# A change to a kernel

A Trainium2 kernel in raw Bass. Each change is traced through the code before it is run; then its result is given, and at the end why.

## The inputs

From the reference program:

~~~python
D_MODEL = 1024
BATCH = 1
SEQ = 512
DEPTH = 1
CHUNK = 64
EPS = 1e-6
A_HEADS = 8
A_HEAD_DIM = 64
A_WIDTH = A_HEADS * A_HEAD_DIM
A_LEFT_CHUNKS = 8
A_MAX_REL = 128
B_HEADS = 8
B_KEY_DIM = 64
B_VAL_DIM = 64
B_KWIDTH = B_HEADS * B_KEY_DIM
B_VWIDTH = B_HEADS * B_VAL_DIM
C_HEADS = 8
C_Q_RANK = 256
C_KV_RANK = 128
C_NOPE = 64
C_ROPE = 32
C_V = 64
C_WIDTH = C_HEADS * C_V
C_QBLOCK = 128
ROPE_BASE = 10000.0
N_BRANCH = 3
BRANCH_WIDTH = 512
D_FF = 4 * D_MODEL
IN_SPLIT_SIZES = (A_WIDTH, A_WIDTH, A_WIDTH,
                  B_KWIDTH, B_KWIDTH, B_VWIDTH, B_VWIDTH,
                  C_Q_RANK, C_KV_RANK, C_ROPE,
                  N_BRANCH * D_MODEL)
IN_COLS = sum(IN_SPLIT_SIZES)
DEPTH_2 = 2
HEAD_DIM = 64
N_FOX_HEADS = D_MODEL // (2 * HEAD_DIM)
N_RET_HEADS = D_MODEL // (2 * HEAD_DIM)
FOX_WIDTH = N_FOX_HEADS * HEAD_DIM
RET_WIDTH = N_RET_HEADS * HEAD_DIM
MIX_WIDTH = FOX_WIDTH + RET_WIDTH
D_FF_2 = -(-8 * D_MODEL // (3 * 128)) * 128
CONV_WIDTH = 3
def setup_inputs(seed=0):
    out = dict(first_inputs(seed))
    for name, value in second_inputs(seed + 1).items():
        if name != "x":
            out[name + "_2"] = value
    return out
def setup_inputs(seed=0):
    import zlib
    import numpy as np
    out = dict(_drawn_inputs(seed))
    spreads = {}
    factors = {'rel_bias': 8.766,
     'mla_q_norm_g': 7.885,
     'mla_kv_norm_g': 6.112,
     'forget_bias_2': 25.696,
     'conv_b_2': 8.0,
     'ple_norm_w_2': 5.489,
     'hgrn_norm_g': 6.527}
    for name, (base, spread) in spreads.items():
        noise = np.random.default_rng([zlib.crc32(name.encode()), seed]).standard_normal(out[name].shape)
        drawn = base * np.exp(spread * noise) if base else spread * noise
        out[name] = __import__('jax').numpy.asarray(drawn.astype(out[name].dtype))
    for name, factor in factors.items():
        out[name] = (out[name] * factor).astype(out[name].dtype)
    return out
~~~

## The kernel

This version passes the check below. Parts that the changes do not touch are left out, as marked.

~~~python
import numpy as np
import concourse.bass as bass
from concourse import mybir
F32 = mybir.dt.float32
F32R = mybir.dt.float32r
U32 = mybir.dt.uint32
I32 = mybir.dt.int32
ALU = mybir.AluOpType
ACT = mybir.ActivationFunctionType
AX = mybir.AxisListType
P = 128
T = 512
D = 1024
KD = D // P
TT = T // P
HEADS = 8
PAIRS = HEADS // 2
# ... lines 18 to 28 left out
QH = NOPE + ROPE
MASKED = -1.0e30
LEVELS = (0, 256, 128, 64, 32, 16, 8, 4, 2, 1)
LOOK = 2
N_A, N_B, N_C, N_UP, N_MERGE, N_O, N_FF = 0, 12, 28, 32, 36, 84, 92
N_BLOCK1 = N_FF + 64
O_FL, O_F, O_R, O_O = 0, 1, 13, 29
O_FFN = (37, 61, 85)
O_GATE, O_PLE = 105, 113
PER_LAYER = 116
# ... lines 39 to 49 left out
def build(nc, dram, out):
# ... lines 51 to 64 left out
    wa = sb("wa", [P, 8, T])
    wb = sb("wb", [P, 8, T])
    wv = sb("wv", [P, TT, T])
    qcur = sb("qcur", [P, 2, T])
    kcur = sb("kcur", [P, 2, T])
    vcur = sb("vcur", [P, TT, P])
    probs = sb("probs", [P, 2, T])
    probs_t = sb("probs_t", [P, 2, T])
    tab = sb("tab", [P, 2, T])
# ... lines 74 to 77 left out
    rstd = sb("rstd", [P, T])
# ... lines 79 to 83 left out
    merged_hi = alias("merged_hi", "wa", [P, KD, T], F32R)
    merged_lo = alias("merged_lo", "wb", [P, KD, T], F32R)
    positions = alias("positions", "vcur", [P, T], I32)
# ... lines 87 to 95 left out
    augq, augk = wb[0:2, 0:2, :], wb[0:2, 2:4, :]
    padded = alias("padded", "tab", [P, T + 2])
    acc = nc.alloc_psum_tensor("acc", [P, 4, T], F32)
    sc = nc.alloc_psum_tensor("sc", [P, 2, T], F32)
# ... lines 100 to 105 stand in the diff
        first = PARAMS[name][0]
        if isinstance(i, int):
            return params[0:rows, first + i:first + i + 1]
        return params[0:rows, bass.ds(i + first, 1)]
    sems, starts = {}, {}
    def S(name, start=0):
        if name not in sems:
            sems[name] = nc.alloc_semaphore(name)
            if start:
                starts[name] = start
        assert starts.get(name, 0) == start, name
        return sems[name]
# ... lines 118 to 121 left out
    lo_done = S("lo_done", 2)
    gemm_done = S("gemm_done", 4)
    acc_free = S("acc_free", 4)
    def high_free(n):
        return n + 1
    def settle(eng):
        eng.sem_inc(passed, 1)
    def panel_done(n):
        return n + 5
    block = nc.Block()
    with block as blk:
# ... lines 133 to 167 left out
        def _(pe):
# ... lines 169 to 174 left out
            def tile_products(dst, slot, unit, width, k_tiles, src, base=0, ready=None, part=None):
                for k in part or range(k_tiles):
                    if ready:
                        pe.wait_ge(ready[0], ready[1] + (k + 1))
                    cut = slice(unit + k * width, unit + (k + 1) * width)
                    last = products(dst, (w_hi[:, slot, cut], w_lo[:, slot, cut]),
                                    (src[0][:, base + k, :], src[1][:, base + k, :]), k == 0, k == k_tiles - 1)
                return last
            act_in, y_in, merged_in = (act_hi, act_lo), (y_hi, y_lo), (merged_hi, merged_lo)
            def gemm(layer, first, count, k_tiles, src, ready=None):
                def one(n, slot, ready):
                    pe.wait_ge(lo_done, n + 3)
                    pe.wait_ge(acc_free, n + 1)
                    tile_products(acc[:, slot, :], slot, 0, P, k_tiles, src, 0, ready).then_inc(gemm_done, 1)
                fours = count // 4 if count >= 8 else 0
                if fours:
                    with pe.Fori(0, fours) as i:
                        for j in range(4):
                            one(layer + i * 4 + (first + j), (first + j) % 4, ready if j == 0 else None)
                for j in range(4 * fours, count):
                    one(layer + (first + j), (first + j) % 4, ready if j == 0 else None)
# ... lines 196 to 240 left out
            def guest_panels(n0, slot0):
                def half(u):
                    n, slot = n0 + u // 2, (slot0 + u // 2) % 4
                    if u % 2 == 0:
                        pe.wait_ge(lo_done, n + 3)
                        pe.wait_ge(acc_free, n + 1)
                        tile_products(acc[:, slot, :], slot, 0, P, KD, act_in, part=range(0, 4))
                    else:
                        tile_products(acc[:, slot, :], slot, 0, P, KD, act_in, part=range(4, KD)).then_inc(gemm_done, 1)
                return half
# ... lines 251 to 263 left out
            def scores_c(u):
                hh, qt, kw = head_scores(u, True)
                return add_mask(u, qt, "mask")
            def scores_f(u):
# ... lines 268 to 271 left out
            def linear_outputs(name, pair, piece):
                pe.wait_ge(S(name + "_st", 1), pair + 2)
                pe.wait_ge(S(name + "_ofree", 1), pair + 1)
                for hh in range(2):
                    rows = slice(HD * hh, HD * hh + HD)
                    for it in range(TT):
                        for jt in range(it + 1):
# ... lines 279 to 287 stand in the diff
                pe.wait_ge(S("a_bias"), p * 16 + 16)
                softmax_pair(p, scores_a, p, guest_panels(p * 4 + N_B, N_B))
            pe.wait_ge(acc_free, N_C + 4)
# ... lines 291 to 296 left out
            with pe.Fori(0, PAIRS) as p:
                pe.wait_ge(S("b_stage"), p + 1)
                pe.wait_ge(S("b_ofree", 1), p + 1)
                transpose_values("b", p, po)
                for v, half in enumerate(LEVELS):
                    if v:
                        pe.wait_ge(S("b_x"), p * 9 + v)
                    for hh in range(2):
# ... lines 305 to 317 left out
                        else:
                            cuts = [(tab[rows, v % 2, t * P:(t + 1) * P], tab[rows, v % 2, t * P:(t + 1) * P], P)
                                    for t in range(TT)]
                        for t, (keys, queries, w) in enumerate(cuts):
# ... lines 322 to 330 stand in the diff
                    last = nc.tensor.matmul(sc[:, first // 2, :], c["ones"], wb[:, k, :],
                                            start=k == first, stop=k == first + count - 1)
                last.then_inc(S("c_sum"), 1)
            pe.wait_ge(S("c_rotin"), 1)
            nc.tensor.matmul(po[:, :], c["rope"], wv[:, 3, :], start=True, stop=True).then_inc(S("c_rot"), 1)
            pe.wait_ge(S("cn_split"), 3)
            for q in range(2):
                n, slot = N_UP + q, (N_UP + q) % 4
                pe.wait_ge(lo_done, n + 3)
                pe.wait_ge(acc_free, n + 4)
                for h in range(4):
                    last = tile_products(acc[0:QH, h, :], slot, h * 2 * QH, QH, 2, y_in, 8)
                last.then_inc(gemm_done, 1)
            n, slot = N_UP + 2, (N_UP + 2) % 4
            pe.wait_ge(lo_done, n + 3)
            pe.wait_ge(acc_free, n + 4)
            for h in range(4):
                last = tile_products(acc[:, h, :], slot, h * P, P, 1, y_in, 10)
            last.then_inc(gemm_done, 1)
            n, slot = N_UP + 3, (N_UP + 3) % 4
            pe.wait_ge(lo_done, n + 3)
            pe.wait_ge(acc_free, n + 4)
            for t in range(TT):
                cut = slice(t * P, (t + 1) * P)
                last = products(acc[:, t, :], (y_hi[:, 10, cut], y_lo[:, 10, cut]),
                                (w_hi[:, slot, 0:512], w_lo[:, slot, 0:512]), True, True)
            last.then_inc(gemm_done, 1)
            for h in range(HEADS):
                pe.wait_ge(S("c_rotin"), 2 + h // 4)
                pe.wait_ge(S("c_rotused"), 1 + h)
# ... lines 361 to 379 stand in the diff
            with pe.Fori(0, 4) as i:
                gemm(i * 16, N_FF, 8, KD, act_in, (S("norm_split"), 8))
                gemm(i * 16, N_FF + 8, 8, KD, y_in, (S("g_split"), i * 8))
            norm(2)
            pe.wait_ge(S("const_loaded"), 64)
            with pe.Fori(0, LAYERS) as l:
                layer = l * PER_LAYER
                normed_gemm(layer, N_BLOCK1 + O_FL, 13, l * 3 + 3, l * 3 + 2)
                with pe.Fori(0, PAIRS) as p:
# ... lines 389 to 404 stand in the diff
                        hh, jt = divmod(u, 4)
                        rows = slice(HD * hh, HD * hh + HD)
                        pe.wait_ge(S("r_sfree", 4), pair * 8 + (u + 1))
                        nc.tensor.matmul(lev_bank[u % 4][:, 0:T - jt * P], kcur[rows, 0, jt * P:(jt + 1) * P],
                                         qcur[rows, 0, jt * P:T], start=True, stop=True).then_inc(S("r_s"), 1)
# ... lines 410 to 417 stand in the diff
                done = 0
                for ch, tiles in enumerate(CHUNKS2):
                    first = N_BLOCK1 + O_FFN[ch]
                    if ch == 0:
                        normed_gemm(layer, first, 2 * tiles, l * 3 + 4, l * 3 + 3)
# ... lines 423 to 428 left out
                for q in range(3):
                    n, slot = layer + (N_BLOCK1 + O_PLE + q), (O_PLE + q) % 4
                    pe.wait_ge(lo_done, n + 3)
                    pe.wait_ge(acc_free, n + 4)
                    for m in range(3 if q < 2 else 2):
                        last = tile_products(acc[:, m, :], slot, m * 2 * P, P, 2, y_in, 8)
                    last.then_inc(gemm_done, 1)
            norm(9)
        @blk.scalar
        def _(act):
# ... lines 439 to 443 left out
            def high(half, full, number):
                act.wait_ge(raw_loaded[number % 2], (half + number // 2) * 16 + 16)
                act.wait_ge(gemm_done, high_free(full + number))
                nc.scalar.copy(w_hi[:, number % 4, :], raw[:, number % 2, :]).then_inc(hi_done, 1)
            def split_ahead(half, full, first, count, body=None):
                fours = count // 4 if count >= 8 else 0
                if fours:
                    with act.Fori(0, fours) as i:
                        for j in range(4):
                            high(half + i * 2, full + i * 4, first + LOOK + j)
                            if body:
                                body(i * 4 + j, j % 2)
                for j in range(4 * fours, count):
                    high(half, full, first + LOOK + j)
                    if body:
                        body(j, j % 2)
            def high_of_tile(name, k, dst, src):
                act.wait_ge(S(name + "_h"), k + 1)
                nc.scalar.copy(dst, src).then_inc(S(name + "_hi"), 1)
            def factor(dst, src, scale, eps):
                nc.scalar.activation(dst, src, ACT.Ln, bias=par(eps), scale=scale)
                act.drain()
                return nc.scalar.activation(dst, dst, ACT.Exp, scale=-0.5)
            def norm_tile(r, k, odd, split=None, gains=None, i0=0):
# ... lines 468 to 473 left out
                if split is not None:
                    nc.scalar.activation(act_hi[:, k, :], x[:, k, :], ACT.Copy,
                                         scale=par(gains, i0 + k)).then_inc(S("norm_hi"), 1)
                act.wait_ge(S("norm_added", 2), r * 8 + k + 1)
                settle(act)
                nc.scalar.activation(probs_t[:, odd, :], x[:, k, :], ACT.Square).then_inc(S("norm_sq"), 1)
            def norm_factor(r):
                act.wait_ge(S("norm_sum"), r + 1)
                factor(rstd[:, :], sc[:, 0, :], 1.0 / D, "eps").then_inc(S("norm_rstd"), 1)
            def norm(r, split=None, gains=None, i0=0):
# ... lines 484 to 490 stand in the diff
                    act.wait_ge(S("soft_max"), unit0 + (u + 1))
                    act.wait_ge(S("soft_t", 2), unit0 + (u + 1))
                    nc.scalar.activation(probs[:, u % 2, 0:kw], sc[:, u % 2, 0:kw], ACT.Exp, bias=neg_max[u % 2],
                                         accum_out=prob_sum[u % 2]).then_inc(S("soft_exp", 2), 1)
                def copy_t(u):
                    kw = (u % 4 + 1) * P
                    act.wait_ge(S("soft_t", 2), unit0 + (u + 3))
                    act.wait_ge(S("soft_pv", 2), unit0 + (u + 1))
                    nc.scalar.copy(probs_t[:, u % 2, 0:kw], pt[:, 0:kw]).then_inc(S("soft_tcopy", 1), 1)
# ... lines 500 to 507 stand in the diff
                        work(u)
            def in_place(func, ready, done, k, tile, **kw):
                act.wait_ge(S(ready), k + 1)
                settle(act)
                nc.scalar.activation(tile, tile, func, **kw).then_inc(S(done), 1)
# ... lines 513 to 518 left out
            with act.Fori(0, PAIRS) as p:
                act.dma_start(tab[:, :, :], dram["bias"][p]).then_inc(S("a_bias"), 16)
                def gates_b(u):
                    tmp = decay_tmp[:, :]
                    if u == 5:
                        act.wait_ge(S("b_z"), p + 1)
                        settle(act)
                        nc.scalar.activation(wa[:, p + 4, :], wb[:, p, :], ACT.Sigmoid, scale=-1.0).then_inc(S("b_key"), 1)
                        nc.scalar.activation(tmp, tmp, ACT.Exp)
                        act.drain()
                        nc.scalar.activation(tmp, tmp, ACT.Ln, bias=par("one")).then_inc(S("b_softplus"), 1)
                    if u == 8:
                        in_place(ACT.Exp, "b_neglog", "b_inv", p, tmp)
                        in_place(ACT.Ln, "b_mixed", "b_mixedlog", p, tmp)
                        in_place(ACT.Silu, "b_g", "b_gsilu", p, wb[:, p + 4, :])
                        nc.scalar.activation(wa[:, p, :], wa[:, p, :], ACT.Silu).then_inc(S("b_qsilu"), 1)
                softmax_pair(p, lambda j: high(p * 2, p * 4, N_B + LOOK + j), gates_b)
            with act.Fori(0, PAIRS) as p:
# ... lines 537 to 554 stand in the diff
            for k in range(3):
                high_of_tile("cn", k, y_hi[:, 8 + k, :], wb[:, k, :])
            for k in range(2):
# ... lines 558 to 571 stand in the diff
                with act.Fori(0, 2) as ii:
                    for j in range(4):
                        high(i * 8 + ii * 2, i * 16 + ii * 4, N_FF + LOOK + j)
                        high_of_tile("g", i * 8 + ii * 4 + j, y_hi[:, ii * 4 + j, :], probs[:, 0, :])
                split_ahead(i * 8, i * 16, N_FF + 8, 8)
            act.dma_start(consts[:, 4:6, :], dram["consts2"]).then_inc(S("const_loaded"), 16)
            norm(2)
            with act.Fori(0, LAYERS) as l:
# ... lines 580 to 585 left out
                act.drain()
                nc.scalar.activation(fl, fl, ACT.Ln, bias=par("one", rows=8)).then_inc(S("f_softplus"), 1)
                act.wait_ge(S("f_cum"), l + 1)
# ... lines 589 to 594 stand in the diff
                    act.dma_start(wb[0:1, 0:2, :], cum_dram[0:1, bass.ds(p * 2, 2), :]).then_inc(S("f_aug"), 16)
                    act.dma_start(wb[1:2, 2:4, :], cum_dram[1:2, bass.ds(p * 2, 2), :]).then_inc(S("f_aug"), 16)
                    def gates_r(u):
# ... lines 598 to 612 stand in the diff
                act.dma_start(wv[:, 0:2, :], dram["p"][l]).then_inc(S("e_loaded"), 16)
                done = 0
                for ch, count in enumerate(CHUNKS2):
                    first = N_BLOCK1 + O_FFN[ch]
                    with act.Fori(0, count // 2) as i:
                        for j in range(4):
                            high(half + i * 2, full + i * 4, first + LOOK + j)
                            if j % 2:
                                act.wait_ge(S("h_conv"), l * FT2 + i * 2 + (done + j // 2 + 1))
# ... lines 622 to 630 left out
                for k in range(2):
                    nc.scalar.copy(y_hi[:, 8 + k, :], wv[:, k, :]).then_inc(S("e_hi"), 1)
# ... lines 633 to 641 left out
        def _(dve):
# ... lines 643 to 653 left out
            def evacuate(layer, first, count, dst_of, signal=None):
                def one(n, slot, i):
                    dve.wait_ge(gemm_done, panel_done(n))
                    v.tensor_tensor(dst_of(i), acc[:, slot, :], rstd[:, :], ALU.mult).then_inc(acc_free, 1)
                    if signal:
                        dve.drain().then_inc(S(signal), 1)
                each(layer, first, count, one)
# ... lines 661 to 672 left out
            def low_of_tile(name, k, src, hi, lo):
                dve.wait_ge(S(name + "_hi"), k + 1)
                v.tensor_tensor(lo, src, hi, ALU.subtract).then_inc(S(name + "_split"), 1)
                dve.drain()
# ... lines 677 to 695 left out
            def split_here(src, tile, done):
                v.tensor_copy(y_hi[:, tile, :], src)
                dve.drain()
                v.tensor_tensor(y_lo[:, tile, :], src, y_hi[:, tile, :], ALU.subtract).then_inc(S(done), 1)
            def stage(name, p, scale=1.0):
                v.tensor_scalar(qcur[:, 0, :], wa[:, p, :], scale, None, ALU.mult)
                v.tensor_copy(kcur[:, 0, :], wa[:, p + 4, :])
                v.tensor_copy(vstage, wv[:, p, :])
                dve.drain().then_inc(S(name + "_stage"), 1)
# ... lines 705 to 707 left out
            def guest(n, slot, dst, signal=None):
                dve.wait_ge(gemm_done, panel_done(n))
                v.tensor_tensor(dst, acc[:, slot, :], rstd[:, :], ALU.mult).then_inc(acc_free, 1)
                dve.drain()
                if signal:
                    dve.nop().then_inc(S(signal), 1)
            def softmax_pair(pair, tile, values=None, work=None):
                unit0 = pair * 8
                def row_max(u):
                    kw = (u % 4 + 1) * P
                    dve.wait_ge(S("soft_s"), unit0 + (u + 1))
                    v.tensor_reduce(neg_max[u % 2], sc[:, u % 2, 0:kw], AX.X, ALU.max,
                                    negate=True).then_inc(S("soft_max"), 1)
                def normalise(u):
                    kw = (u % 4 + 1) * P
                    dve.wait_ge(S("soft_exp", 2), unit0 + (u + 3))
                    v.reciprocal(inv_sum[u % 2], prob_sum[u % 2])
                    dve.drain()
                    v.tensor_scalar(probs[:, u % 2, 0:kw], probs[:, u % 2, 0:kw], inv_sum[u % 2], None,
                                    ALU.mult).then_inc(S("soft_p"), 1)
                for u in range(9):
                    if u < 8:
                        row_max(u)
                    if u == 0 and values is not None:
                        copy_values("soft", values, po[:, :])
                    if u:
                        normalise(u - 1)
                    if work:
                        work(u)
                dve.wait_ge(S("soft_pv", 2), unit0 + 10)
                v.tensor_copy(y_hi[:, tile, :], po[:, :])
                dve.drain()
                v.tensor_tensor(y_lo[:, tile, :], po[:, :], y_hi[:, tile, :], ALU.subtract)
                dve.drain().then_inc(S("soft_ofree", 1), 1)
                dve.nop().then_inc(S("soft_y"), 1)
# ... lines 743 to 799 left out
            with dve.Fori(0, PAIRS) as p:
# ... lines 801 to 824 left out
                def collect(n):
                    h = LEVELS[n]
                    for hh in range(2):
# ... lines 828 to 831 left out
                        if h == 0:
                            ident = c["ident"].rearrange("p (o i) -> p o i", o=1).broadcast_to([P, TT, P])
                            last = v.tensor_tensor(s_diag[:, hh, :, :], tiles, ident, ALU.mult)
                        elif h == 256:
                            last = v.tensor_copy(s_256[:, hh, :, :], bank.rearrange("p (t i) -> p t i", i=256))
                        elif h == 128:
                            last = v.tensor_copy(s_128[:, hh, :, :], tiles[:, 0:2, :])
                        else:
                            mask = masks[:, n - 3, :].bitcast(mybir.dt.uint32).rearrange("p (o i) -> p o i", o=1)
                            last = v.copy_predicated(s_diag[:, hh, :, :], mask.broadcast_to([P, TT, P]), tiles)
                        last.then_inc(S("b_sfree", 4), 1)
# ... lines 843 to 846 left out
                        exponents(n + 1)
                    decayed(n)
                    collect(n - 1)
# ... lines 850 to 862 stand in the diff
            c2 = float(np.round((two_pi - c1) * 2 ** 22) / 2 ** 22)
            c3 = two_pi - c1 - c2
            magic = 1.5 * 2 ** 23
            ang, turn = probs_t[:, 0, :], probs_t[:, 1, :]
            dve.wait_ge(S("pos_loaded"), 16)
# ... lines 868 to 879 left out
            v.tensor_scalar(tab[:, 0, :], ang, pi, -pi, ALU.min, ALU.max).then_inc(S("c_angle"), 1)
            v.tensor_scalar(ang, ang, 0.5 * np.pi, None, ALU.add)
            dve.drain()
            v.tensor_scalar(turn, ang, np.pi, -two_pi, ALU.is_gt, ALU.mult)
            dve.drain()
            v.tensor_tensor(ang, ang, turn, ALU.add)
# ... lines 886 to 892 stand in the diff
                gain = par("q_g", k) if k < 2 else par("kv_g")
                v.scalar_tensor_tensor(wb[:, k, :], wv[:, k, :], gain, probs[:, k // 2, :],
                                       ALU.mult, ALU.mult).then_inc(S("cn_h"), 1)
                low_of_tile("cn", k, wb[:, k, :], y_hi[:, 8 + k, :], y_lo[:, 8 + k, :])
# ... lines 897 to 903 left out
            for q in range(2):
                dve.wait_ge(gemm_done, panel_done(N_UP + q))
                v.tensor_copy(wa[0:QH, 4 * q:4 * q + 4, :], acc[0:QH, :, :]).then_inc(acc_free, 1)
                dve.drain().then_inc(S("c_rotin"), 1)
            dve.wait_ge(gemm_done, panel_done(N_UP + 2))
            by_pair = wb[0:HD, :, :].rearrange("p (h two) t -> p h two t", two=2)
            v.tensor_copy(by_pair[:, :, 0, :], acc[0:HD, :, :])
            v.tensor_copy(by_pair[:, :, 1, :], acc[HD:P, :, :]).then_inc(acc_free, 1)
            dve.wait_ge(gemm_done, panel_done(N_UP + 3))
            v.tensor_copy(wv[:, :, :], acc[:, :, :]).then_inc(acc_free, 1)
            for h in range(HEADS):
                dve.wait_ge(S("c_rot"), 2 + h)
                rotate(wa[0:QH, h, :], QH, sin[0:QH], cos[0:QH]).then_inc(S("c_rotused"), 1)
            dve.drain()
            with dve.Fori(0, PAIRS) as p:
                for b in range(2):
                    v.tensor_scalar(qcur[0:QH, b, :], wa[0:QH, p * 2 + b, :], QH ** -0.5, None, ALU.mult)
# ... lines 921 to 947 stand in the diff
                def relu_squared(n, slot, j):
                    dve.wait_ge(gemm_done, panel_done(n))
                    v.scalar_tensor_tensor(probs[:, 1, :], acc[:, slot, :], 0.0, rstd[:, :],
                                           ALU.max, ALU.mult).then_inc(acc_free, 1)
                    dve.drain()
                    v.tensor_tensor(probs[:, 0, :], probs[:, 1, :], probs[:, 1, :], ALU.mult).then_inc(S("g_h"), 1)
# ... lines 954 to 963 left out
            with dve.Fori(0, LAYERS) as l:
                layer = l * PER_LAYER
                norm(l * 3 + 3, l * 3 + 2, "attn_w", l * KD)
                dve.wait_ge(S("norm_rstd"), l * 3 + 4)
                dve.wait_ge(gemm_done, panel_done(layer + (N_BLOCK1 + O_FL)))
                fz, ft, fneg, fone = (wb[0:8, i, :] for i in (5, 6, 7, 4))
                v.tensor_tensor(fz, acc[0:8, O_FL % 4, :], rstd[0:8, :], ALU.mult).then_inc(acc_free, 1)
# ... lines 971 to 976 left out
                v.scalar_tensor_tensor(fz, fz, 0.0, ft, ALU.min, ALU.subtract)
                dve.drain()
                v.tensor_tensor_scan(ft, fone, fz, 0.0, ALU.mult, ALU.add)
                dve.drain()
# ... lines 981 to 1010 stand in the diff
                        hh, jt = divmod(u, 4)
                        w = T - jt * P
                        dve.wait_ge(S("r_s"), pair * 8 + (u + 1))
                        v.tensor_tensor(s_ret[hh][:, s_off[jt]:s_off[jt] + w], lev_bank[u % 4][:, 0:w],
# ... lines 1015 to 1031 stand in the diff
                v.memset(padded[:, 0:2], 0.0)
                done = 0
                for ch, tiles in enumerate(CHUNKS2):
                    first = N_BLOCK1 + O_FFN[ch]
                    with dve.Fori(0, tiles // 2) as i:
                        for j in range(2):
                            n = layer + i * 4 + (first + 2 * j)
                            slot = (first + 2 * j) % 4
# ... lines 1040 to 1042 left out
                            dve.wait_ge(gemm_done, panel_done(n))
                            v.tensor_tensor(padded[:, 2:T + 2], acc[:, slot, :], rstd[:, :], ALU.mult).then_inc(acc_free, 1)
# ... lines 1045 to 1071 left out
                for q in range(3):
                    dve.wait_ge(gemm_done, panel_done(layer + (N_BLOCK1 + O_PLE + q)))
                    w = 3 if q < 2 else 2
                    gate = wa[:, 3 * q:3 * q + w, :]
# ... lines 1076 to 1098 left out
def constant_arrays():
# ... lines 1100 to 1120 left out
    rotary = np.stack([np.sin(ang.astype(np.float64)), np.cos(ang.astype(np.float64))], 1).astype(np.float32)
# ... lines 1122 to 1130 left out
def feature_panels(w, width=P):
    k, m = w.shape[0] // P, w.shape[1] // width
    return w.reshape(k, P, m, width).transpose(2, 1, 0, 3).reshape(m, P, k * width)
def in_turns(*parts):
    return np.stack(parts, 1).reshape(-1, *parts[0].shape[1:])
# ... lines 1136 to 1139 left out
def lay_out(a):
    arrays, inv_freq = constant_arrays()
# ... lines 1142 to 1144 left out
    aq, ak, av, bq, bf, bi, bg, cq, ckv, ckr, gates = (w[:, s[i]:s[i + 1]] for i in range(11))
    cat = np.concatenate
    fp = feature_panels
    arrays["w_in1"] = cat([fp(aq), fp(ak), fp(av), in_turns(fp(bq), fp(bf), fp(bi), fp(bg)), fp(cq), fp(ckv),
                           fp(padded_columns(ckr, NOPE))])
# ... lines 1150 to 1158 stand in the diff
    layers = {n: [] for n in SEGMENTS2}
    for l in range(LAYERS):
        w = f(a["w_in_2"])[l]
# ... lines 1162 to 1164 left out
        both = np.stack([feature_panels(up[:, :FF2]), feature_panels(up[:, FF2:])], 1)
# ... lines 1166 to 1203 left out
def program(nc, arrays):
    dram = {}
    for n, v in arrays.items():
        dram[n] = nc.dram_tensor("in_" + n, v.shape, mybir.dt.from_np(v.dtype), kind="ExternalInput").ap()
# ... lines 1208 to 1220 left out
    arrays = lay_out(inputs)
# ... lines 1222 to 1225 left out
~~~

## The check

Each version is built for the chip and then run in the instruction-level simulator with its race detector on. The run must end, and the outputs must be finite and agree with the reference within bounds. A version can fail by a data race, a semaphore race, a deadlock, NaN or inf, wrong values, a read of memory that it has not written, or a refusal by the build. The simulator fills memory that was never written with NaN and refuses most reads of bytes that still belong to an earlier tile.

## Change 1, to the kernel above

~~~diff
--- before.py
+++ after.py
@@ -100,6 +100,8 @@
     po = nc.alloc_psum_tensor("po", [P, T], F32)
     pt = nc.alloc_psum_tensor("pt", [P, T], F32)
     vstage = qcur[:, 1, :]
+    mean_bank = [po[:, :], pt[:, :], sc[:, 0, :], sc[:, 1, :]]
+    b_stat = [qcur[:, 0, :], qcur[:, 1, :], kcur[:, 0, :], kcur[:, 1, :]]
     lev_bank = [sc[:, 0, :], sc[:, 1, :], acc[:, 0, :], acc[:, 1, :]]
     cum_dram = nc.dram_tensor("cum_dram", (2, HEADS, T), F32).ap()
     def par(name, i=0, rows=P):
@@ -279,9 +281,9 @@
                             last = nc.tensor.matmul(po[rows, it * P:(it + 1) * P], vcur[:, jt, rows],
                                                     piece(hh, jt, it), start=jt == 0, stop=jt == it)
                 last.then_inc(S(name + "_pv"), 1)
-            def head_mean(ready, done, r, src):
-                pe.wait_ge(S(ready), r + 1)
-                nc.tensor.matmul(pt[:, :], c["head_mean"], src, start=True, stop=True).then_inc(S(done), 1)
+            def head_mean(ready, count, done, p, src):
+                pe.wait_ge(S(ready), count)
+                nc.tensor.matmul(mean_bank[p], c["head_mean"], src, start=True, stop=True).then_inc(S(done), 1)
             normed_gemm(0, N_A, 12, 0, 0)
             with pe.Fori(0, PAIRS) as p:
                 pe.wait_ge(S("soft_stage"), p + 1)
@@ -322,9 +324,11 @@
                             last = nc.tensor.matmul(bank[:, t * w:(t + 1) * w], keys, queries, start=True, stop=True)
                         last.then_inc(S("b_s"), 1)
                 linear_outputs("b", p, hgrn_piece)
-                head_mean("b_sq", "b_mean", p, kcur[:, 1, :])
             pe.wait_ge(S("b_ofree", 1), PAIRS + 1)
-            gemm(0, N_C, 4, KD, act_in)
+            for p in range(PAIRS):
+                gemm(0, N_C + p, 1, KD, act_in)
+                head_mean("b_sq", p + 1, "b_mean", p, b_stat[p])
+            pe.wait_ge(S("b_rstd"), PAIRS)
             for first, count in ((0, 2), (2, 1)):
                 for k in range(first, first + count):
                     pe.wait_ge(S("c_sq"), k + 1)
@@ -361,19 +365,29 @@
                 nc.tensor.matmul(po[0:QH, :], consts[0:QH, CONSTS.index("rope"), 0:QH], wa[0:QH, h, :],
                                  start=True, stop=True).then_inc(S("c_rot"), 1)
             pe.wait_ge(S("c_rotused"), 1 + HEADS)
+            pe.wait_ge(S("b_y"), PAIRS)
             with pe.Fori(0, PAIRS) as p:
+                def merge_ab(u):
+                    n, slot = p * 8 + (N_MERGE + u), (N_MERGE + u) % 4
+                    pe.wait_ge(lo_done, n + 3)
+                    pe.wait_ge(acc_free, n + 1)
+                    if u % 2 == 0:
+                        last = tile_products(acc[:, slot, :], slot, 0, P, KD, act_in)
+                    else:
+                        last = tile_products(acc[:, slot, :], slot, 0, P, 4, y_in, 4 * (u // 2 % 2))
+                    last.then_inc(gemm_done, 1)
                 pe.wait_ge(S("soft_stage"), p + 5)
-                softmax_pair(p + 4, scores_c)
+                softmax_pair(p + 4, scores_c, guest=merge_ab)
             pe.wait_ge(S("soft_y"), 2 * PAIRS)
             with pe.Fori(0, 4) as i:
-                for j in range(12):
-                    n, slot = i * 12 + (N_MERGE + j), (N_MERGE + j) % 4
+                for j in range(4):
+                    n, slot = i * 4 + (N_MERGE + 32 + j), (N_MERGE + j) % 4
                     pe.wait_ge(lo_done, n + 3)
                     pe.wait_ge(acc_free, n + 1)
                     if j % 2 == 0:
                         last = tile_products(acc[:, slot, :], slot, 0, P, KD, act_in)
                     else:
-                        last = tile_products(acc[:, slot, :], slot, 0, P, 4, y_in, 4 * (j // 2 % 3))
+                        last = tile_products(acc[:, slot, :], slot, 0, P, 4, y_in, 8)
                     last.then_inc(gemm_done, 1)
             gemm(0, N_O, 8, KD, merged_in, (S("m_split"), 0))
             norm(1)
@@ -389,16 +403,19 @@
                     pair = l * 4 + p
                     pe.wait_ge(S("soft_stage"), pair + 9)
                     pe.wait_ge(S("f_aug"), pair * 32 + 32)
-                    softmax_pair(pair + 8, scores_f, pair + 4,
-                                 guest_panels(layer + p * 4 + (N_BLOCK1 + O_R), O_R))
+                    halves_r = guest_panels(layer + p * 4 + (N_BLOCK1 + O_R), O_R)
+                    def guest_r(u):
+                        halves_r(u)
+                        if u in (4, 6):
+                            j = u // 2 - 2
+                            pe.wait_ge(S("r_qk"), pair * 2 + (j + 1))
+                            nc.tensor.matmul(acc[:, (O_R + j) % 4, :], c["rope"], wa[:, p + 4 * j, :],
+                                             start=True, stop=True).then_inc(S("r_rot"), 1)
+                    softmax_pair(pair + 8, scores_f, pair + 4, guest_r)
                 pe.wait_ge(acc_free, layer + (N_BLOCK1 + O_O + 4))
-                pe.wait_ge(S("soft_ofree", 1), l * 4 + 13)
                 settle(pe)
                 with pe.Fori(0, PAIRS) as p:
                     pair = l * 4 + p
-                    pe.wait_ge(S("r_ofree", 1), pair + 1)
-                    nc.tensor.matmul(po[:, :], c["rope"], wa[:, p, :], start=True, stop=True).then_inc(S("r_rot"), 1)
-                    nc.tensor.matmul(pt[:, :], c["rope"], wa[:, p + 4, :], start=True, stop=True).then_inc(S("r_rot"), 1)
                     pe.wait_ge(S("r_stage"), pair + 1)
                     transpose_values("r", pair, acc[:, 2, :])
                     for u in range(8):
@@ -410,8 +427,12 @@
                     linear_outputs("r", pair,
                                    lambda hh, jt, it: s_ret[hh][:, s_off[jt] + (it - jt) * P:
                                                                 s_off[jt] + (it - jt + 1) * P])
-                    head_mean("r_o", "r_mean", pair, probs[:, 0, :])
-                    head_mean("r_sq", "r_var", pair, probs_t[:, 0, :])
+                pe.wait_ge(S("r_ofree", 1), l * 4 + 5)
+                settle(pe)
+                for p in range(PAIRS):
+                    head_mean("r_o", l * 4 + (p + 1), "r_mean", p, wa[:, p, :])
+                for p in range(PAIRS):
+                    head_mean("r_sq", l * 4 + (p + 1), "r_var", p, wb[:, p, :])
                 pe.wait_ge(S("r_y"), l * 4 + 4)
                 settle(pe)
                 gemm(layer, N_BLOCK1 + O_O, 8, KD, y_in)
@@ -484,7 +505,7 @@
                 for k in range(KD):
                     norm_tile(r, k, k % 2, split, gains, i0)
                 norm_factor(r)
-            def softmax_pair(pair, guest=None, work=None):
+            def softmax_pair(pair, guest=None, work=None, every=2):
                 unit0 = pair * 8
                 def expo(u):
                     kw = (u % 4 + 1) * P
@@ -500,8 +521,8 @@
                 for u in range(9):
                     if u < 8:
                         expo(u)
-                        if guest and u % 2 == 0:
-                            guest(u // 2)
+                        if guest and u % every == 0:
+                            guest(u // every)
                     if u >= 1:
                         copy_t(u - 1)
                     if work:
@@ -537,18 +558,18 @@
                 for v in range(1, len(LEVELS)):
                     e = kcur[:, 1, :] if v % 2 else qcur[:, 1, :]
                     in_place(ACT.Exp, "b_d", "b_e", p * 9 + (v - 1), e)
-                act.wait_ge(S("b_pv"), p + 1)
-                act.wait_ge(S("b_st", 1), p + 2)
-                nc.scalar.activation(kcur[:, 1, :], po[:, :], ACT.Square).then_inc(S("b_sq"), 1)
+            act.wait_ge(S("b_ofree", 1), PAIRS + 1)
+            act.dma_start(positions[:, :], dram["positions"].partition_broadcast(P)).then_inc(S("pos_loaded"), 16)
+            for p in range(PAIRS):
+                nc.scalar.activation(b_stat[p], wa[:, p, :], ACT.Square).then_inc(S("b_sq"), 1)
+            for p in range(PAIRS):
+                high(0, 0, N_C + LOOK + p)
                 act.wait_ge(S("b_mean"), p + 1)
-                factor(qcur[:, 1, :], pt[:, :], 1.0, "eps").then_inc(S("b_rstd"), 1)
-            act.dma_start(positions[:, :], dram["positions"].partition_broadcast(P)).then_inc(S("pos_loaded"), 16)
-            split_ahead(0, 0, N_C, 4)
+                factor(b_stat[p], mean_bank[p], 1.0, "eps").then_inc(S("b_rstd"), 1)
             act.wait_ge(S("c_raw"), 3)
             for k in range(3):
                 nc.scalar.activation(wb[:, k, :], wv[:, k, :], ACT.Square).then_inc(S("c_sq"), 1)
             act.wait_ge(S("c_sum"), 1)
-            act.wait_ge(S("b_ofree", 1), PAIRS + 1)
             factor(probs[:, 0, :], sc[:, 0, :], 1.0 / QR, "eps").then_inc(S("c_rstd"), 1)
             act.wait_ge(S("c_sum"), 2)
             factor(probs[:, 1, :], sc[:, 1, :], 1.0 / KVR, "eps").then_inc(S("c_rstd"), 1)
@@ -558,14 +579,17 @@
                 in_place(ACT.Sin, "c_angle", "c_sincos", k, tab[:, k, :])
             split_ahead(0, 0, N_UP, 4)
             with act.Fori(0, PAIRS) as p:
-                softmax_pair(p + 4)
+                def gate_ab(u):
+                    if u % 2:
+                        in_place(ACT.Sigmoid, "m_z", "m_gate", p * 4 + u // 2, tab[:, 0, :])
+                softmax_pair(p + 4, lambda j: high(p * 4, p * 8, N_MERGE + LOOK + j), gate_ab, 1)
             with act.Fori(0, 4) as i:
-                for j in range(12):
-                    high(i * 6, i * 12, N_MERGE + LOOK + j)
+                for j in range(4):
+                    high(i * 2, i * 4, N_MERGE + 32 + LOOK + j)
                     if j % 2 == 0:
-                        in_place(ACT.Sigmoid, "m_z", "m_gate", i * 6 + j // 2, probs[:, j // 2 % 2, :])
-                    if j % 6 == 5:
-                        high_of_tile("m", i * 2 + j // 6, merged_hi[:, i * 2 + j // 6, :], probs_t[:, 1, :])
+                        in_place(ACT.Sigmoid, "m_z", "m_gate", i * 2 + (16 + j // 2), probs[:, j // 2 % 2, :])
+                    else:
+                        high_of_tile("m", i * 2 + j // 2, merged_hi[:, i * 2 + j // 2, :], probs_t[:, 1, :])
             split_ahead(0, 0, N_O, 8, lambda k, odd: norm_tile(1, k, odd, 1, "ffn_g"))
             norm_factor(1)
             with act.Fori(0, 4) as i:
@@ -589,6 +613,7 @@
                 act.dma_start(cum_dram[0], wb[0:8, 6, :]).then_inc(S("cum_stored"), 16)
                 act.dma_start(cum_dram[1], wb[0:8, 7, :]).then_inc(S("cum_stored"), 16)
                 split_ahead(half, full, N_BLOCK1 + O_F, 12)
+                act.dma_start(tab[:, :, :], dram["rotary"]).then_inc(S("rotary_loaded"), 16)
                 act.wait_ge(S("cum_stored"), l * 32 + 32)
                 with act.Fori(0, PAIRS) as p:
                     pair = l * 4 + p
@@ -598,15 +623,18 @@
                         if u == 8:
                             in_place(ACT.Silu, "r_g", "r_gsilu", pair, wb[:, p + 4, :])
                     softmax_pair(pair + 8, lambda j: high(half + p * 2, full + p * 4, N_BLOCK1 + O_R + LOOK + j), gates_r)
-                act.dma_start(wb[:, 0:2, :], dram["rotary"]).then_inc(S("rotary_loaded"), 16)
+                act.wait_ge(S("r_rotused"), l * 8 + 8)
+                settle(act)
                 with act.Fori(0, PAIRS) as p:
                     pair = l * 4 + p
                     act.wait_ge(S("r_st", 1), pair + 1)
                     act.dma_start(tab[:, :, :], dram["decay"][p]).then_inc(S("decay_loaded"), 16)
-                    act.wait_ge(S("r_d"), pair + 1)
-                    nc.scalar.activation(probs_t[:, 0, :], probs[:, 0, :], ACT.Square).then_inc(S("r_sq"), 1)
-                    act.wait_ge(S("r_var"), pair + 1)
-                    factor(probs[:, 1, :], pt[:, :], 1.0, "gn_eps").then_inc(S("r_rstd"), 1)
+                for p in range(PAIRS):
+                    act.wait_ge(S("r_d"), l * 4 + (p + 1))
+                    nc.scalar.activation(wb[:, p, :], wa[:, p, :], ACT.Square).then_inc(S("r_sq"), 1)
+                for p in range(PAIRS):
+                    act.wait_ge(S("r_var"), l * 4 + (p + 1))
+                    factor(wb[:, p, :], mean_bank[p], 1.0, "gn_eps").then_inc(S("r_rstd"), 1)
                 split_ahead(half, full, N_BLOCK1 + O_O, 8,
                             lambda k, odd: norm_tile(l * 3 + 4, k, odd, l * 3 + 3, "ffn_w", l * KD))
                 norm_factor(l * 3 + 4)
@@ -850,13 +878,9 @@
                 dve.drain()
                 collect(len(LEVELS) - 1)
                 dve.drain().then_inc(S("b_st", 1), 1)
-                dve.wait_ge(S("b_rstd"), p + 1)
-                t = probs_t[:, 1, :]
-                v.scalar_tensor_tensor(t, po[:, :], par("hgrn_g"), qcur[:, 1, :], ALU.mult, ALU.mult)
-                dve.drain()
-                v.tensor_tensor(t, t, wb[:, p + 4, :], ALU.mult)
-                dve.drain()
-                split_here(t, p + 4, "b_y")
+                dve.wait_ge(S("b_pv"), p + 1)
+                settle(dve)
+                v.tensor_copy(wa[:, p, :], po[:, :])
                 dve.drain().then_inc(S("b_ofree", 1), 1)
             two_pi = 2.0 * np.pi
             c1 = 6.28125
@@ -886,7 +910,16 @@
             dve.drain()
             v.tensor_scalar(tab[:, 1, :], ang, pi, -pi, ALU.min, ALU.max).then_inc(S("c_angle"), 1)
             sin, cos = tab[:, 0, :], tab[:, 1, :]
-            evacuate(0, N_C, 4, lambda i: wv[:, i, :], "c_raw")
+            for p in range(PAIRS):
+                evacuate(0, N_C + p, 1, lambda i: wv[:, p, :], "c_raw")
+                dve.wait_ge(S("b_rstd"), p + 1)
+                t = wa[:, p, :]
+                v.scalar_tensor_tensor(t, t, par("hgrn_g"), b_stat[p], ALU.mult, ALU.mult)
+                dve.drain()
+                v.tensor_tensor(t, t, wb[:, p + 4, :], ALU.mult)
+                dve.drain()
+                split_here(t, p + 4, "b_y")
+                dve.drain()
             dve.nop().then_inc(S("c_rotin"), 1)
             for k in range(3):
                 dve.wait_ge(S("c_rstd"), 1 + k // 2)
@@ -921,27 +954,37 @@
                     v.tensor_copy(kcur[0:NOPE, b, :], wb[0:NOPE, p * 2 + b, :])
                 v.tensor_copy(vcur[:, :, :], wv[:, :, bass.ds(p * P, P)])
                 dve.drain().then_inc(S("soft_stage"), 1)
-                softmax_pair(p + 4, p + 8)
+                def merge_ab(u):
+                    if not u:
+                        return
+                    j = u - 1
+                    n, slot = p * 8 + (N_MERGE + j), (N_MERGE + j) % 4
+                    gate, term, total = tab[:, 0, :], tab[:, 1, :], wa[:, p * 2 + j // 4, :]
+                    if j % 2 == 0:
+                        guest(n, slot, gate, "m_z")
+                        return
+                    dve.wait_ge(S("m_gate"), p * 4 + (j // 2 + 1))
+                    dve.wait_ge(gemm_done, panel_done(n))
+                    v.tensor_tensor(total if j % 4 == 1 else term, acc[:, slot, :], gate, ALU.mult).then_inc(acc_free, 1)
+                    dve.drain()
+                    if j % 4 == 3:
+                        v.tensor_tensor(total, total, term, ALU.add)
+                        dve.drain()
+                softmax_pair(p + 4, p + 8, work=merge_ab)
             with dve.Fori(0, 4) as i:
-                for b in range(6):
-                    n = i * 12 + (N_MERGE + 2 * b)
-                    gate = probs[:, b % 2, :]
-                    dve.wait_ge(gemm_done, panel_done(n))
-                    v.tensor_tensor(gate, acc[:, (N_MERGE + 2 * b) % 4, :], rstd[:, :], ALU.mult).then_inc(acc_free, 1)
-                    dve.drain().then_inc(S("m_z"), 1)
-                    dve.wait_ge(S("m_gate"), i * 6 + (b + 1))
+                for b in range(2):
+                    m = i * 2 + b
+                    n = i * 4 + (N_MERGE + 32 + 2 * b)
+                    gate = probs[:, b, :]
+                    guest(n, (N_MERGE + 2 * b) % 4, gate, "m_z")
+                    dve.wait_ge(S("m_gate"), m + 17)
                     dve.wait_ge(gemm_done, panel_done(n + 1))
                     total, term = probs_t[:, 1, :], probs_t[:, 0, :]
-                    v.tensor_tensor(total if b % 3 == 0 else term, acc[:, (N_MERGE + 2 * b + 1) % 4, :],
-                                    gate, ALU.mult).then_inc(acc_free, 1)
+                    v.tensor_tensor(term, acc[:, (N_MERGE + 2 * b + 1) % 4, :], gate, ALU.mult).then_inc(acc_free, 1)
                     dve.drain()
-                    if b % 3:
-                        v.tensor_tensor(total, total, term, ALU.add)
-                        dve.drain()
-                    if b % 3 == 2:
-                        m = i * 2 + b // 3
-                        dve.nop().then_inc(S("m_h"), 1)
-                        low_of_tile("m", m, total, merged_hi[:, m, :], merged_lo[:, m, :])
+                    v.tensor_tensor(total, wa[:, m, :], term, ALU.add)
+                    dve.drain().then_inc(S("m_h"), 1)
+                    low_of_tile("m", m, total, merged_hi[:, m, :], merged_lo[:, m, :])
             add_to_x(0, N_O, (1, 1, "ffn_g", 0))
             dve.wait_ge(S("norm_rstd"), 2)
             with dve.Fori(0, 4) as i:
@@ -981,30 +1024,39 @@
                 v.tensor_scalar(fneg, ft, -1.0, None, ALU.mult).then_inc(S("f_cum"), 1)
                 evacuate(layer, N_BLOCK1 + O_F, 8, lambda i: wa[:, i, :])
                 evacuate(layer, N_BLOCK1 + O_F + 8, 4, lambda i: wv[:, i, :])
+                dve.wait_ge(S("rotary_loaded"), l * 16 + 16)
+                settle(dve)
                 dve.drain()
                 with dve.Fori(0, PAIRS) as p:
                     stage("soft", p, HD ** -0.5)
                     def projections_r(u):
                         n = layer + p * 4 + (N_BLOCK1 + O_R)
-                        if u in (2, 4, 6, 8):
+                        dst = (wa[:, p, :], wa[:, p + 4, :], wv[:, p, :], wb[:, p + 4, :])
+                        if u in (2, 4):
                             j = u // 2 - 1
-                            guest(n + j, (O_R + j) % 4, (wa[:, p, :], wa[:, p + 4, :], wv[:, p, :], wb[:, p + 4, :])[j],
-                                  "r_g" if j == 3 else None)
-                    softmax_pair(l * 4 + p + 8, p, l * 4 + p + 4, projections_r)
-                dve.wait_ge(S("rotary_loaded"), l * 16 + 16)
+                            dve.wait_ge(gemm_done, panel_done(n + j))
+                            v.tensor_tensor(dst[j], acc[:, (O_R + j) % 4, :], rstd[:, :], ALU.mult)
+                            dve.drain().then_inc(S("r_qk"), 1)
+                        if u in (5, 7):
+                            j = u // 2 - 2
+                            t, tmp = dst[j], kcur[:, 1, :]
+                            v.tensor_tensor(t, t, tab[:, 1, :], ALU.mult)
+                            dve.wait_ge(S("r_rot"), pair * 2 + (j + 1))
+                            v.tensor_tensor(tmp, acc[:, (O_R + j) % 4, :], tab[:, 0, :], ALU.mult).then_inc(acc_free, 1)
+                            dve.drain()
+                            v.tensor_tensor(t, t, tmp, ALU.add).then_inc(S("r_rotused"), 1)
+                            dve.drain()
+                        if u in (6, 8):
+                            j = u // 2 - 1
+                            guest(n + j, (O_R + j) % 4, dst[j], "r_g" if j == 3 else None)
+                    pair = l * 4 + p
+                    softmax_pair(pair + 8, p, pair + 4, projections_r)
                 dve.wait_ge(S("r_gsilu"), l * 4 + 4)
                 settle(dve)
                 dve.drain()
                 with dve.Fori(0, PAIRS) as p:
                     pair = l * 4 + p
-                    v.tensor_copy(vstage, wv[:, p, :])
-                    for b, (rot, cur) in enumerate(((po, qcur[:, 0, :]), (pt, kcur[:, 0, :]))):
-                        v.tensor_tensor(cur, wa[:, p + 4 * b, :], wb[:, 1, :], ALU.mult)
-                        dve.wait_ge(S("r_rot"), pair * 2 + (b + 1))
-                        v.tensor_tensor(probs_t[:, b, :], rot[:, :], wb[:, 0, :], ALU.mult)
-                        dve.drain()
-                        v.tensor_tensor(cur, cur, probs_t[:, b, :], ALU.add)
-                    dve.drain().then_inc(S("r_stage"), 1)
+                    stage("r", p)
                     copy_values("r", pair, acc[:, 2, :])
                     dve.wait_ge(S("decay_loaded"), pair * 16 + 16)
                     for u in range(8):
@@ -1015,17 +1067,22 @@
                                         tab[:, hh, 0:w], ALU.mult).then_inc(S("r_sfree", 4), 1)
                     dve.drain().then_inc(S("r_st", 1), 1)
                     dve.wait_ge(S("r_pv"), pair + 1)
-                    o = probs[:, 0, :]
-                    v.tensor_copy(o, po[:, :]).then_inc(S("r_o"), 1)
-                    dve.wait_ge(S("r_mean"), pair + 1)
-                    v.tensor_tensor(o, o, pt[:, :], ALU.subtract).then_inc(S("r_d"), 1)
-                    dve.wait_ge(S("r_rstd"), pair + 1)
-                    v.tensor_tensor(o, o, probs[:, 1, :], ALU.mult)
+                    settle(dve)
+                    v.tensor_copy(wa[:, p, :], po[:, :])
+                    dve.drain().then_inc(S("r_ofree", 1), 1)
+                    dve.nop().then_inc(S("r_o"), 1)
+                for p in range(PAIRS):
+                    dve.wait_ge(S("r_mean"), l * 4 + (p + 1))
+                    v.tensor_tensor(wa[:, p, :], wa[:, p, :], mean_bank[p], ALU.subtract).then_inc(S("r_d"), 1)
+                for p in range(PAIRS):
+                    o = wa[:, p, :]
+                    dve.wait_ge(S("r_rstd"), l * 4 + (p + 1))
+                    v.tensor_tensor(o, o, wb[:, p, :], ALU.mult)
                     dve.drain()
                     v.tensor_tensor(o, o, wb[:, p + 4, :], ALU.mult)
                     dve.drain()
                     split_here(o, p + 4, "r_y")
-                    dve.drain().then_inc(S("r_ofree", 1), 1)
+                    dve.drain()
                 add_to_x(layer, N_BLOCK1 + O_O, (l * 3 + 4, l * 3 + 3, "ffn_w", l * KD))
                 dve.wait_ge(S("norm_rstd"), l * 3 + 5)
                 settle(dve)
@@ -1150,9 +1207,9 @@
     arrays["w_c_q"] = feature_panels(f(a["mla_w_uq"])[0], QH).reshape(2, 4, P, 2 * QH).transpose(0, 2, 1, 3).reshape(2, P, -1)
     ukv = f(a["mla_w_ukv"])[0].reshape(KVR, HEADS, 2, HD)
     arrays["w_c_kv"] = np.stack([ukv[:, :, 0].reshape(P, 512), ukv[:, :, 1].reshape(P, 512)])
-    gate = feature_panels(gates).reshape(3, KD, P, 1024).transpose(1, 0, 2, 3)
-    branch = np.stack([feature_panels(f(a["w_branch"])[0, b]) for b in range(3)], 1)
-    arrays["w_gate"], arrays["w_branch"] = gate.reshape(24, P, 1024), branch.reshape(24, P, 512)
+    gate = fp(gates).reshape(3, KD, P, 1024)
+    branch = [fp(f(a["w_branch"])[0, b]) for b in range(3)]
+    arrays["w_gate"], arrays["w_branch"] = (cat([in_turns(w[0], w[1]), w[2]]) for w in (gate, branch))
     ff1 = feature_panels(f(a["w_ff1"])[0]).reshape(4, 8, P, 1024)
     ff2 = np.stack([feature_panels(part) for part in f(a["w_ff2"])[0].reshape(4, D, D)])
     arrays["w_rest1"] = cat([feature_panels(f(a["w_out"])[0]), cat([ff1, ff2], 1).reshape(64, P, 1024)])
~~~

### Trace

1. Hunks in order.
 - `mean_bank` (po, pt, sc0, sc1) and `b_stat` (four halves of qcur and kcur) are added.
 - PE `head_mean` takes a count and a bank index, and leaves the B loop. `gemm(0, N_C + p, 1, ...)` alternates with it, then `b_rstd` is awaited.
 - PE runs 8 merge panels as guests of each C pair; 16 panels remain after.
 - The retention rotary moves into the forget-attention guests, on acc. Retention means move after the loop.
 - ACT: `every`, late B statistics, `gate_ab`, rotary into `tab`, late retention statistics.
 - DVE: B and R outputs are parked in wa and normalised later. Merge totals go to wa, and the rotary is done in place in wa.
 - Host: gate and branch panels are reordered.

2. B parking: does `v.tensor_copy(wa[:, p, :], po[:, :])` destroy a needed q? `stage` copies wa[:, p] to qcur at the head of the pair, and later pairs use other tiles. `b_pv` p+1 precedes the copy, and the drain carrying `b_ofree` follows it. ACT waits `b_ofree` 5 (start 1 plus 4) before the positions DMA into vcur and before the squares into b_stat. All level matmuls and the last PV are then complete.

3. B statistics: `head_mean` p waits `b_sq` p+1, all of which follow `b_ofree` 5, so po, pt and sc are free. ACT `factor` reads bank p after `b_mean` p+1 and overwrites b_stat[p], already consumed by that matmul. sc is reused by `c_sum` only after `b_rstd` 4.
 Deadlock test: high(30) needs gemm_done 31, panel 26, which is done. Panel 28 needs only highs made earlier, and panel 30 needs high(30), issued at p=0 before any mean wait. High(33) needs panel 29, and PE does not wait for ACT's p=3 there. DVE takes panel 28+p, then waits `b_rstd` p+1, with no cycle. ACT squares wv[:, 0:3] into wb[:, 0:3] after `c_raw` 3; DVE reads wb 4 to 7 there. Disjoint.

4. Merge order: `in_turns(w[0], w[1])` gives m0b0, m0b1, m1b0 and so on, 16 pairs or 32 panels, then 8 pairs of branch c, 16 panels. 36+48 = 84 = N_O. PE bases for u=1,3,5,7 are 0,4,0,4; DVE totals for j=1,3 go to wa[2p], for j=5,7 to wa[2p+1]. The tail uses base 8 and wa[m], m=0..7. Values line up.

5. Does the total in wa[2p], wa[2p+1] overwrite queries? Those two heads were staged into qcur for this very pair before `soft_stage`; later pairs use higher tiles. `tab` held sin and cos, whose last read is in the `rotate` loop before the drain. At j=2 the gate overwrites tab[:, 0] only after j=1 on the same engine read it and was drained.

6. Counts: ACT at u=1,3,5,7 waits `m_z` p*4+1..4; DVE raises it at u=1,3,5,7. DVE at u=2,4,6,8 waits `m_gate` p*4+1..4. Tail: ACT waits i*2+17+j//2 and DVE `m + 17`, 17 to 24. high at u is panel 38+8p+u and needs panel 34+8p+u, PE guest u-2. Guest u needs its high from ACT step u-2. No cycle shows. Panel 36 waits only acc_free 37, while N_UP+3 filled every acc bank; `soft_stage` 5 comes after all those copies, so this closes.

7. Tail: `merged_hi` aliases wa. ACT writes wa[m] after `m_h`, raised by the drain after wa[m] was read. DVE rewrites probs_t[:, 1] after `m_hi`. merged_lo in wb follows the last key staging. `b_y` 4 orders y tiles 0 to 7 before the first guest.

8. Rotary load: the DMA into tab at layer 1 follows ACT's wait on `f_cum`, after all `padded` uses by DVE. DVE waits `rotary_loaded` l*16+16. The decay DMA waits `r_rotused` l*8+8, two per pair, and `r_st` pair+1 afterwards.

9. Guest rotary, first pair. DVE u=2 writes wa[:, 0] from acc slot 1 and raises `r_qk` to 1. PE guest 4 waits 1, then overwrites slot 1 with rope times wa[:, 0]; its half panel sits in slot 3, another bank. DVE u=5 runs `v.tensor_tensor(t, t, tab[:, 1, :], ALU.mult)` before `wait_ge(S("r_rot"), ...)`. Can this write race with PE's read of t?
 At u=5 DVE has passed `row_max(5)`, which waited `soft_s` for scores 5. If PE issues guest 4 after scores 4 and before scores 5, that signal covers the rope matmul, since the Trainium skill's TensorE page says matmuls start and complete in program order. For u=7, guest 6 and scores 7 relate the same way. The body of PE's `softmax_pair` is left out. ACT and DVE both use step u for unit u with guest work after it, which fits the safe order but does not prove it. With scores issued one unit ahead this would be a data race.

10. acc_free there comes in the order j0, j2, j1, j3 (u=5,6,7,8). Could the next pair's slot for j1 be taken early? PE waits next `soft_stage`, which follows u=8, so all four are free. kcur[:, 1] as tmp is outside `stage`, which fills only kcur[:, 0].

11. Retention: `stage("r", p)` reads rotated wa, then wa[:, p] takes po after `r_pv`. `r_ofree` reaches l*4+5 after four pairs. The means use mean_bank after it. DVE subtracts, `r_d` leads to `r_sq`, then PE overwrites the same bank, so the read is ordered. ACT's factor overwrites wb[:, p] after `r_var`; gates stay in wb 4 to 7. The dropped `soft_ofree` wait is covered by `r_stage` before po is written.

12. Everything visible closes by counts. The riskiest new access is the in-place cosine multiply ahead of the `r_rot` wait, closed by `dve.wait_ge(S("soft_s"), unit0 + (u + 1))` provided guest 4 precedes scores 5. The forecast is a pass, with a data race as the alternative.

Verdict before the run: it passes the check (chance of passing: 70 in 100).

### Result

The version passed the check.

## Why change 1 passed

A near version failed with a data race:

~~~text
PsumBankConflict: PSUM bank conflict (core 0): DVE READ(po) and the earlier PE WRITE(po) both use PSUM bank 6, partitions 0-31, and nothing orders them: the earlier instruction is PE instruction #5437 and engine DVE is only synchronized with PE instructions through #5436.
Prior Instruction I-2710 :  PE Matmult wait:S[r_o]>=R[PE_tmp_2707] out=[dt.float32@po_set:[[512, 128], [1, 512]]] in=[dt.float32@wa_set:[[4096, 128], [1, 512]], dt.float32@consts_set+384:[[768, 128], [1, 128]]] start_tensor_calc=True stop_tensor_calc=True tile_size=(128, 128) tile_position=(0, 0)  update:S[r_mean]++1
[cut]
~~~

From that version to this one:

~~~diff
--- before.py
+++ after.py
@@ -428,4 +428,6 @@
                                    lambda hh, jt, it: s_ret[hh][:, s_off[jt] + (it - jt) * P:
                                                                 s_off[jt] + (it - jt + 1) * P])
+                pe.wait_ge(S("r_ofree", 1), l * 4 + 5)
+                settle(pe)
                 for p in range(PAIRS):
                     head_mean("r_o", l * 4 + (p + 1), "r_mean", p, wa[:, p, :])
@@ -878,4 +880,5 @@
                 dve.drain().then_inc(S("b_st", 1), 1)
                 dve.wait_ge(S("b_pv"), p + 1)
+                settle(dve)
                 v.tensor_copy(wa[:, p, :], po[:, :])
                 dve.drain().then_inc(S("b_ofree", 1), 1)
@@ -1065,4 +1068,5 @@
                     dve.drain().then_inc(S("r_st", 1), 1)
                     dve.wait_ge(S("r_pv"), pair + 1)
+                    settle(dve)
                     v.tensor_copy(wa[:, p, :], po[:, :])
                     dve.drain().then_inc(S("r_ofree", 1), 1)
~~~

The easiest place to break is the reuse of `po` after the last retention pair. DVE waits `r_pv` and runs `v.tensor_copy(wa[:, p, :], po[:, :])`, while the next PE write to `po` is the first `head_mean`, because `mean_bank[0]` is `po`. Its own wait is `r_o` at `l * 4 + 1`, met since the first pair was parked. It therefore says nothing about the copy of the fourth pair.

The line that holds is `pe.wait_ge(S("r_ofree", 1), l * 4 + 5)`. The semaphore starts at 1 and gains one per pair from the drain after each copy, so in layer l the value l*4+5 means all four copies are done.

The near version lacked that wait. It also lacked three `settle` calls, which add no wait of PE on DVE in the printed code and whose own part the run does not separate. Its message names the PE matmul that waits on `r_o`, reads `wa`, writes `po` and raises `r_mean`: #5437. DVE was ordered only through #5436, likely the last value matmul, which carries `r_pv`; the DVE read is likely the fourth pair's copy. The deciding rule comes from the code and the message: a wait on an early count does not cover the last reader. The PSUM page agrees that two engines in one bank and quadrant must be kept apart, and on a chip the mean could also replace values not yet copied. No chip run was made.

The trace in hindsight. The forecast was right. Step 11 decided it: it saw `r_ofree` reach l*4+5 after four pairs and put the means after that wait. It did not spell out that `r_o` at l*4+1 is too weak for the first mean, which is what the near run shows. Step 12 ranked the in-place cosine multiply as the riskiest access; the near failure was elsewhere. Step 9 rested on the left-out body of PE's `softmax_pair`, and step 8 partly on left-out lines of the second layer loop. The pass settles in the simulator that no race was reported at the cosine multiply; it does not show the left-out order itself, nor anything about the chip.

To carry over. When per-pair reductions move behind the loop and reuse its output bank, check that the first one waits for the last pair's read of that bank, since a wait counted for the first pair is already met.
